# A change to a kernel

A Trainium2 kernel in raw Bass. Each change is traced through the code before it is run; then its result is given, and at the end why.

## The inputs

From the reference program:

~~~python
D_MODEL = 1024
BATCH = 1
SEQ = 256
DEPTH = 1
N_HEADS = 8
HEAD_DIM = 64
ATTN_WIDTH = N_HEADS * HEAD_DIM
ROPE_THETA = 10000.0
MOBA_BLOCK = 256
MOBA_TOPK = 3
Q_CHUNK = 64
SSM_GROUP_SIZE = 16
SSM_GROUPS = 32
SSM_WIDTH = SSM_GROUPS * SSM_GROUP_SIZE
SSM_STATE = 64
DT_MIN = 0.001
DT_MAX = 0.1
IN_WIDTH = SSM_WIDTH + 3 * ATTN_WIDTH + 2 * D_MODEL
N_EXPERTS = 32
TOP_K = 4
D_FF = D_MODEL
SWIGLU_ALPHA = 1.702
SWIGLU_LIMIT = 7.0
MOE_BLOCK = 128
NORM_EPS = 1e-6
NEG_INF = -1e30
DEPTH_2 = 2
NEG_INF_2 = -1e30
TINY = 1e-30
D_FF_2 = 2816
Q_BLOCK = 128
MLA_HEADS = 8
MLA_NOPE = 64
MLA_ROPE = 32
MLA_V = 64
MLA_Q_LORA = 256
MLA_KV_LORA = 128
GLA_HEADS = 4
GLA_DK = 64
GLA_DV = 128
GLA_GATE_RANK = 16
GLA_GATE_TAU = 16.0
GLA_CHUNK = 64
NSA_HEADS = 16
NSA_KV_GROUPS = 4
NSA_HEAD_DIM = 64
NSA_CMP_LEN = 32
NSA_CMP_STRIDE = 16
NSA_CMP_HIDDEN = 128
NSA_SEL_LEN = 64
NSA_TOP_N = 16
NSA_WINDOW = 512
NSA_Q_BLOCK = 64
NSA_FORCE_SCORE = 1e4
HY_IN = sum(HY_SPLITS)
def setup_inputs(seed=0):
    out = dict(first_inputs(seed))
    for name, value in second_inputs(seed + 1).items():
        if name != "x":
            out[name + "_2"] = value
    return out
def setup_inputs(seed=0):
    import zlib
    import numpy as np
    out = dict(_drawn_inputs(seed))
    spreads = {}
    factors = {'ffn_post_g': 3.179,
     'ssm_lam_re': 200.0,
     'b_gate': 8.0,
     'b_up': 8.0,
     'b_down': 8.0,
     'ffn_norm_2': 3.745,
     'mix_norm_2': 3.271,
     'mla_q_norm_2': 8.0,
     'mla_kv_norm_2': 8.0,
     'gla_b_a_2': 3.35,
     'gla_out_norm_2': 7.688,
     'nsa_pos_k_2': 21.42,
     'final_norm_2': 22.846,
     'nsa_pos_v_2': 23.142,
     'ssm_c_re': 4.657}
    for name, (base, spread) in spreads.items():
        noise = np.random.default_rng([zlib.crc32(name.encode()), seed]).standard_normal(out[name].shape)
        drawn = base * np.exp(spread * noise) if base else spread * noise
        out[name] = jnp.asarray(drawn.astype(out[name].dtype))
    for name, factor in factors.items():
        out[name] = (out[name] * factor).astype(out[name].dtype)
    return out
~~~

## The kernel

This version passes the check below. Parts that the changes do not touch are left out, as marked.

~~~python
from contextlib import ExitStack
import numpy as np
import concourse.bass as bass
from concourse import mybir
F32 = mybir.dt.float32
I32 = mybir.dt.int32
ALU = mybir.AluOpType
ACT = mybir.ActivationFunctionType
AX_X = mybir.AxisListType.X
P = 128
S = 256
TT = S // P
D = 1024
KT = D // P
# ... lines 15 to 17 left out
E = 32
TOP_K = 4
DFF = 1024
DFF2 = 2816
STEP_COLS = 256
STEP_TILES = STEP_COLS // P
# ... lines 24 to 29 stand in the diff
SSM_G, SSM_C, SSM_N = 32, 16, 64
SSM_W = SSM_G * SSM_C
SSM_TILES = SSM_G * SSM_N // P
SSM_Q = 4
HEADS, HD = 8, 64
# ... lines 35 to 37 left out
GLA_H, GLA_DK, GLA_DV, GLA_RANK, GLA_TAU, CHUNK = 4, 64, 128, 16, 16.0, 64
NCH = S // CHUNK
NSA_H, NSA_G = 16, 4
CMP_LEN, CMP_STRIDE, CMP_HID = 32, 16, 128
N_CMP = (S - CMP_LEN) // CMP_STRIDE + 1
SLOT = STEP_WIDTH
# ... lines 44 to 50 left out
TURN = 6.283185
PARAMS = [("c", KT), ("lam_re", SSM_TILES), ("lam_im", SSM_TILES), ("log_dt", SSM_TILES), ("d_skip", SSM_W // P),
# ... lines 53 to 59 stand in the diff
          ("e", 4, "inv_freq_64", 32)]
def offsets(table):
    at, out = 0, {}
# ... lines 63 to 66 left out
PARAM_AT, PARAM_W = offsets(PARAMS)
CONST_AT, CONST_W = offsets(CONSTS)
ANGLE_AT, ANGLE_W = offsets([(n, w) for n, _, _, w in ANGLES])
ADA_COLS = 768
ADA_UNITS = 16
ADA_N = ADA_COLS // 2
HYA = Q_LORA + KV_LORA + MLA_ROPE + GLA_RANK
SIGNALS = """small_loaded rows_loaded step_dve step_act step_pool phase_end
 cond_sig cond_ready ada_ready ada_act ada_dve
 sumsq meansq root xn_ready xT_ready hT_act hT_dve x_ready
 proj_ready proj_act proj_dve rope_dve rope_pool
 ssm_prep_act ssm_prep_dve trig_arg trig_done table_free bu_ready bu_read rotated ssm_y_ready ssm_y_read gelu_in gelu_done glu_ready glu_sig ys_ready
# ... lines 79 to 86 stand in the diff
 out_ready out_read final_loaded stored arena_free""".split()
class Steps:
    def __init__(self, engine, sem):
        self.engine, self.sem, self.n = engine, sem, 0
    def mark(self, instruction):
        instruction.then_inc(self.sem, 1)
        self.n += 1
        return instruction
    def wait(self):
        self.engine.wait_ge(self.sem, self.n)
class Item:
    def __init__(self, src, width, slot, free, landed):
        self.src, self.width, self.slot, self.free, self.landed = src, width, slot, free, landed
class Unit:
    def __init__(self, kind, first, last, at, dv, gate=None, q=None, k=None, v=None, p=None, out=None):
        self.kind, self.first, self.last, self.at, self.dv, self.gate = kind, first, last, at, dv, gate
# ... lines 103 to 110 stand in the diff
        nonlocal turn
        slot = turn % 3
        turn += 1
        landed[slot] += 16
        plan[name] = Item(src, width, slot, freed[slot], landed[slot])
        order.append(plan[name])
        freed[slot] = done
# ... lines 118 to 124 left out
    for j in range(4):
        item(f"merge{j}", ("merge", j), SLOT, (sig["merge_ready"], 2 * j + 2))
# ... lines 127 to 140 stand in the diff
    for j in range(4):
        item(f"hy{j}", ("hy_in", j), HYA * KT if j == 0 else 4096, (sig["proj_ready"], 8 + 2 * j + 2))
# ... lines 143 to 148 left out
        item(f"nsa{j}", ("nsa_in", j), 4096, (sig["proj_ready"], 16 + 2 * j + 2))
    item("nsa_c", ("nsa_c", 0), 4096 + 384 + 128, (sig["cmp_kv"], 2))
# ... lines 151 to 157 stand in the diff
def con(k, name, a=None, b=None):
    lo, hi = CONST_AT[name]
    return k["consts"][:, lo + (a or 0):(lo + b if b is not None else hi)]
# ... lines 161 to 164 left out
def end_phase(k, eng, n):
    eng.drain().then_inc(k["sig"]["phase_end"], 1)
    eng.wait_ge(k["sig"]["phase_end"], 4 * n)
def ada_scalar(k, act):
    s = k["sig"]
    act.wait_ge(s["small_loaded"], 64)
    act.activation(k["cond"][:, 0:KT], par(k, "c"), ACT.Sigmoid).then_inc(s["cond_sig"], 1)
    for u in range(0, ADA_UNITS, 2):
        act.wait_ge(s["ada_ready"], u + 1)
        act.activation(k["rows"][:, u * ADA_N:(u + 1) * ADA_N], k["ps"][u % 4][:, 0:ADA_N], ACT.Copy).then_inc(s["ada_act"], 1)
def ada_vector(k, dve):
# ... lines 176 to 178 left out
    k["vs"].mark(dve.tensor_tensor(k["cond"][:, KT:2 * KT], k["cond"][:, 0:KT], par(k, "c"), ALU.mult))
    k["vs"].mark(dve.memset(k["one_row"][:, :], 1.0))
# ... lines 181 to 188 stand in the diff
    dve.wait_ge(s["ada_dve"], 8)
# ... lines 190 to 195 left out
            k["vs"].mark(dve.scalar_tensor_tensor(out=r, in0=r, scalar=1.0, in1=g, op0=ALU.add, op1=ALU.mult))
        else:
            k["vs"].mark(dve.tensor_tensor(r, r, g, ALU.mult))
    k["vs"].wait()
    dve.drain().then_inc(s["x_ready"], 1)
def ada_tensor(k, pe):
# ... lines 202 to 204 left out
    for u in range(ADA_UNITS):
        j, half = divmod(u, 2)
        it = k["plan"][f"ada{j}"]
        if half == 0:
            pe.wait_ge(k["landed"][it.slot], it.landed)
        if u >= 4:
            pe.wait_ge(s["ada_act"] if u % 2 == 0 else s["ada_dve"], (u - 4) // 2 + 1)
        bank = k["ps"][u % 4][:, 0:ADA_N]
        pe.matmul(bank, k["one_row"][0:1, :], k["ada_b"][0:1, u * ADA_N:(u + 1) * ADA_N], start=True, stop=False)
        for kt in range(KT):
            at = kt * ADA_COLS + half * ADA_N
# ... lines 216 to 219 left out
    vs = k["vs"]
# ... lines 221 to 224 left out
        lo, hi = ANGLE_AT[name]
# ... lines 226 to 236 left out
        vs.mark(dve.scalar_tensor_tensor(out=ang, in0=turns, scalar=-part, in1=ang, op0=ALU.mult, op1=ALU.add))
# ... lines 238 to 252 left out
def norm_scalar(k, act, i, gain):
# ... lines 254 to 259 left out
    for b in range(2):
        act.wait_ge(s["xT_ready"], 4 * i + b + 1)
        for kk in range(2):
            kt = 2 * b + kk
            src = k["ps"][b][:, kk * S:(kk + 1) * S]
            if gain is None:
                ins = act.activation(k["hT"][:, kt, :], src, ACT.Copy)
            else:
                ins = act.activation(k["hT"][:, kt, :], src, ACT.Copy, scale=gain[:, kt:kt + 1])
# ... lines 269 to 271 left out
    vs = k["vs"]
# ... lines 273 to 280 left out
            dve.tensor_scalar(k["xn"][:, t, :], k["x"][:, t, :], r, None, ALU.mult).then_inc(s["xn_ready"], 1)
        else:
            g, sh = rows
            vs.mark(dve.scalar_tensor_tensor(out=k["xn"][:, t, :], in0=k["x"][:, t, :], scalar=r, in1=g, op0=ALU.mult, op1=ALU.mult))
            vs.wait()
            dve.tensor_tensor(k["xn"][:, t, :], k["xn"][:, t, :], sh, ALU.add).then_inc(s["xn_ready"], 1)
# ... lines 287 to 289 left out
            ins = dve.tensor_copy(k["hT"][:, 2 * b:2 * b + 2, :].rearrange("p a b -> p (a b)"), k["ps"][b][:, :])
# ... lines 291 to 293 left out
                ins = dve.tensor_scalar(k["hT"][:, kt, :], k["ps"][b][:, kk * S:(kk + 1) * S], gain[:, kt:kt + 1], None, ALU.mult)
# ... lines 295 to 326 left out
        bank = k["ps"][u % 4][:, 0:d.shape[1]]
# ... lines 328 to 336 left out
        for ff in range(2):
# ... lines 338 to 346 left out
    lo, hi = src[:, :, 0:half], src[:, :, half:2 * half]
# ... lines 348 to 356 left out
    lo, hi = ANGLE_AT[name]
    return table[0:p, lo:hi]
def ssm_prep_vector(k, dve):
    s, vs, w = k["sig"], k["vs"], k["ssm_small"]
# ... lines 361 to 431 left out
    time = spread(con(k, "time"), SSM_Q)
# ... lines 433 to 437 left out
        lo = spread_last(k["ssm_small"][:, 7 * n + q * SSM_Q:7 * n + (q + 1) * SSM_Q], S)
# ... lines 439 to 466 left out
    s, vs = k["sig"], k["vs"]
# ... lines 468 to 503 left out
    lo = PARAM_AT["d_skip"][0]
# ... lines 505 to 539 left out
        for ff in range(2):
# ... lines 541 to 562 left out
        k["vs"].mark(dve.tensor_tensor(y, y, k["ssm_sig"][:, b, :], ALU.mult))
# ... lines 564 to 570 left out
        for src, n, col in pieces:
# ... lines 572 to 581 left out
        src = k["ps"][b % 4][0:n, 0:cols]
# ... lines 583 to 610 left out
        bank = k["ps"][u.full % 2]
# ... lines 612 to 616 left out
        bank = k["ps"][2 + u.all % 2]
# ... lines 618 to 648 left out
    s, vs = k["sig"], k["vs"]
# ... lines 650 to 686 left out
        for t, (lo, hi) in enumerate(((0, P), (P, 3 * P))):
# ... lines 688 to 707 left out
        lo = HD * (h % 2)
# ... lines 709 to 718 left out
        lo = MLA_V * (h % 2)
# ... lines 720 to 729 left out
        lo, g = HD * (h % 2), h // (NSA_H // NSA_G)
# ... lines 731 to 743 left out
def merge_tensor(k, pe):
    s = k["sig"]
    pe.wait_ge(s["o_copied"], HEADS)
    for m in range(4):
# ... lines 748 to 750 left out
        for ff in range(2):
# ... lines 752 to 754 left out
            gate, branch = k["ps"][2 * (u % 2)], k["ps"][2 * (u % 2) + 1]
            for g in range(2):
                for kt in range(KT):
                    at = (g * KT + kt) * 256 + ff * P
                    pe.matmul(gate[:, g * S:(g + 1) * S], w[:, at:at + P], k["hT"][:, kt, :], start=kt == 0, stop=kt == KT - 1)
                for kt in range(4):
                    at = 4096 + (g * 4 + kt) * 256 + ff * P
# ... lines 762 to 772 left out
    s, vs = k["sig"], k["vs"]
# ... lines 774 to 776 left out
        vs.mark(dve.tensor_tensor(m, m, k["ps"][2 * (u % 2) + 1][:, :], ALU.mult))
        vs.wait()
        dve.tensor_tensor(k["catT"][:, u, :], m[:, 0:S], m[:, S:2 * S], ALU.add).then_inc(s["merged"], 1)
def out_tensor(k, pe, names, base, src):
    s = k["sig"]
    for half, name in enumerate(names):
        it = k["plan"][name]
        pe.wait_ge(k["landed"][it.slot], it.landed)
        for t in range(TT):
            bank = k["ps"][4 + 2 * half + t]
# ... lines 787 to 789 left out
def post_norm_scalar(k, act, sem, sem_at, src, done, base):
    s = k["sig"]
    for u in range(4):
        if sem is not None:
            act.wait_ge(sem, sem_at[u])
        half, t = divmod(u, 2)
# ... lines 796 to 799 left out
def post_norm_vector(k, dve, src, done, base, row):
    s, vs = k["sig"], k["vs"]
# ... lines 802 to 804 left out
    dve.tensor_scalar(k["ss"][:, 2:4], k["ss"][:, 0:2], 1.0 / D, EPS, ALU.mult, ALU.add).then_inc(s["post_mean"], 1)
    dve.wait_ge(s["post_root"], base + 1)
    vs.mark(dve.reciprocal(k["ss"][:, 4:6], k["ss"][:, 2:4]))
    vs.wait()
    for u in range(4):
        half, t = divmod(u, 2)
        g = k["rows"][:, row * D + half * 512:row * D + (half + 1) * 512]
        x = k["x"][:, t, half * 512:(half + 1) * 512]
        vs.mark(dve.scalar_tensor_tensor(out=k["fold"][:, :], in0=src(half, t), scalar=k["ss"][:, 4 + t:5 + t], in1=g, op0=ALU.mult, op1=ALU.mult))
# ... lines 814 to 816 left out
    dve.drain().then_inc(s["x_ready"], 1)
def router_tensor(k, pe):
    s = k["sig"]
    lo = PARAM_AT["router_w"][0]
    for t in range(TT):
# ... lines 822 to 827 stand in the diff
    mm.then_inc(s["weights_T"], 1)
    pe.wait_ge(s["weights_T_done"], 1)
    pe.wait_ge(s["tie_loaded"], 32)
    for half in range(2):
        for t in range(TT):
            mm = pe.matmul(k["ps"][2 * half + t][:, :], k["wT"][0:E, t * P:(t + 1) * P], k["b_down"][0:E, half * 512:(half + 1) * 512], start=True, stop=True)
    mm.then_inc(s["y_init"], 1)
def router_vector(k, dve):
    s, vs = k["sig"], k["vs"]
    dve.wait_ge(s["router_ready"], 1)
    lg = k["logits"]
    for t in range(TT):
        vs.mark(dve.tensor_tensor(lg[:, t, :], k["ps"][4][:, t * E:(t + 1) * E], par(k, "router_b"), ALU.add))
# ... lines 841 to 844 left out
    dve.tensor_scalar(k["stat"][:, 0, 2:4], k["stat"][:, 0, 0:2], -1.0, None, ALU.mult).then_inc(s["router_in"], 1)
    dve.wait_ge(s["tie_loaded"], 32)
    for t in range(TT):
        mine, other = spread_last(lg[:, t, :], E), spread(lg[:, t, :], E)
        vs.mark(dve.tensor_tensor(k["rank_eq"][:, :, :], other, mine, ALU.is_equal))
        vs.mark(dve.tensor_tensor(k["rank_gt"][:, :, :], other, mine, ALU.is_gt))
        vs.wait()
        vs.mark(dve.tensor_tensor(k["rank_eq"][:, :, :], k["rank_eq"][:, :, :], k["tie"][:, :, :], ALU.mult))
        vs.wait()
        vs.mark(dve.tensor_tensor(k["rank_gt"][:, :, :], k["rank_gt"][:, :, :], k["rank_eq"][:, :, :], ALU.add))
# ... lines 855 to 860 stand in the diff
    vs.wait()
# ... lines 862 to 866 left out
    for t in range(TT):
# ... lines 868 to 879 stand in the diff
    for t in range(TT):
        act.activation(k["wexp"][:, t, :], k["logits"][:, t, :], ACT.Exp, bias=k["stat"][:, 0, 2 + t:3 + t]).then_inc(s["router_exp"], 1)
def gate_up(k, pe, n, slot, parity, landed):
    s = k["sig"]
    w = k["ring"][slot]
    pe.wait_ge(k["landed"][slot], landed)
    pe.wait_ge(s["gu_drained"], n + 1)
    for g in range(2):
        bank = k["ps"][2 * parity + g]
        for ff in range(STEP_TILES):
            for kt in range(KT):
                at = g * STEP_GATE + kt * STEP_COLS + ff * P
                mm = pe.matmul(bank[:, ff * S:(ff + 1) * S], w[:, at:at + P], k["hT"][:, kt, :], start=kt == 0, stop=kt == KT - 1)
    mm.then_inc(s["gu_ready"], 1)
def down(k, pe, n, slot, parity, first, last):
    s = k["sig"]
    w = k["ring"][slot]
    pe.wait_ge(s["act_ready"], n + 2)
    for ff in range(STEP_TILES):
        for t in range(TT):
            for half in range(2):
                at = 2 * STEP_GATE + ff * D + half * 512
# ... lines 902 to 983 stand in the diff
    gu(0)
    for m in range(FFN_STEPS):
        if m + 1 < FFN_STEPS:
            gu(m + 1)
# ... lines 988 to 1000 stand in the diff
        dve.drain().then_inc(s["gu_drained"], 1)
    dve.wait_ge(s["down_done"], 2 + base + FFN_STEPS)
    for u in range(4):
        half, t = divmod(u, 2)
        x = k["x"][:, t, half * 512:(half + 1) * 512]
        vs.mark(dve.scalar_tensor_tensor(out=x, in0=k["ps"][4 + u][:, :], scalar=0.5, in1=x, op0=ALU.mult, op1=ALU.add))
    vs.wait()
# ... lines 1008 to 1014 stand in the diff
        if m >= 1:
            act.wait_ge(s["act_ready"], n + 1)
        act.activation(k["sg"][:, :], k["ps"][2 * (n % 2)][:, :], ACT.Sigmoid).then_inc(s["sig_ready"], 1)
def add_out_vector(k, dve, base):
    s, vs = k["sig"], k["vs"]
    for u in range(4):
        half, t = divmod(u, 2)
        dve.wait_ge(s["out_ready"], base + u + 1)
        x = k["x"][:, t, half * 512:(half + 1) * 512]
        vs.mark(dve.tensor_tensor(x, x, k["ps"][4 + u][:, :], ALU.add))
    vs.wait()
    dve.drain().then_inc(s["x_ready"], 1)
# ... lines 1027 to 1032 left out
        for c, (lo, w) in enumerate(((0, Q_LORA), (Q_LORA, KV_LORA))):
# ... lines 1034 to 1038 left out
    s, vs = k["sig"], k["vs"]
# ... lines 1040 to 1046 left out
        for c, (lo, w) in enumerate(((0, Q_LORA), (Q_LORA, KV_LORA))):
# ... lines 1048 to 1053 left out
    lo = PARAM_AT["q_norm"][0]
# ... lines 1055 to 1060 left out
def lora_tensor(k, pe):
# ... lines 1062 to 1065 left out
    for t in range(TT):
        for i in range(4):
# ... lines 1068 to 1074 left out
            else:
                at = 2 * 768 + (i - 2) * 512
# ... lines 1077 to 1113 left out
    at = (2 * t + h // 2) * P
# ... lines 1115 to 1119 left out
        mm = pe.matmul(k["ps"][6][:, c * S:(c + 1) * S], k["params"][0:GLA_RANK, wa + c * P:wa + (c + 1) * P], k["gaT"][0:GLA_RANK, :], start=True, stop=True)
# ... lines 1121 to 1127 left out
        lo = 64 * hh
# ... lines 1129 to 1157 left out
    s, vs = k["sig"], k["vs"]
# ... lines 1159 to 1162 left out
        vs.mark(dve.tensor_scalar(z[:, c, :], k["ps"][6][:, c * S:(c + 1) * S], k["params"][:, ba + c:ba + c + 1], None, ALU.add))
# ... lines 1164 to 1179 left out
        last = b[:, :, CHUNK - 1:CHUNK].to_broadcast([P, NCH, CHUNK])
# ... lines 1181 to 1259 left out
def cmp_tensor(k, pe):
# ... lines 1261 to 1265 left out
        for kt in range(KT):
# ... lines 1267 to 1270 left out
        lo = 64 * c
# ... lines 1272 to 1283 left out
        mm = pe.transpose(k["ps"][4][:, g * N_CMP:(g + 1) * N_CMP], k["kcmp"][0:N_CMP, g, :, :].rearrange("p a b -> p (a b)"), con(k, "ident")[0:N_CMP, 0:N_CMP])
# ... lines 1285 to 1287 left out
    for odd in range(2):
        for n in range(NSA_H):
            t, h = n // 8, n % 8 * 2 + odd
            lo, g = HD * odd, h // (NSA_H // NSA_G)
            at = n * N_CMP
# ... lines 1293 to 1295 left out
    s, vs = k["sig"], k["vs"]
# ... lines 1297 to 1317 left out
    add, one = con(k, "cmp_add"), con(k, "cmp_one")
# ... lines 1319 to 1345 left out
def cmp_scalar(k, act):
    s = k["sig"]
    act.wait_ge(s["gate_in"], 1)
    act.activation(k["gates"][:, :, :].rearrange("p a b -> p (a b)"), k["ps"][6][:, 0:96], ACT.Sigmoid).then_inc(s["gate_sig"], 1)
    for c in range(2):
        act.wait_ge(s["cmp_h"], c + 1)
        act.activation(k["hidT"][:, c, :], k["ps"][4 + c][:, 0:NSA_G * N_CMP], ACT.Sigmoid).then_inc(s["cmp_sig"], 1)
# ... lines 1353 to 1355 left out
def program(nc, src, out):
    ctx = ExitStack()
    with ctx:
        def sem(name):
# ... lines 1360 to 1367 stand in the diff
            k[name] = t
            return t
        ring = [place(ctx, f"slot{i}", [P, SLOT]) for i in range(3)]
# ... lines 1371 to 1375 left out
        work = place(ctx, "work", [P, 2560])
# ... lines 1377 to 1427 left out
        first = dict(k)
        moe = ExitStack()
# ... lines 1430 to 1432 left out
        place(moe, "rank_eq", [P, E, E])
        place(moe, "rank_gt", [P, E, E])
# ... lines 1435 to 1444 stand in the diff
            target[name] = stack.enter_context(nc.sbuf_tensor(f"{name}_{'h' if target is second else 'n'}", shape, F32))
# ... lines 1446 to 1476 left out
        last = ExitStack()
# ... lines 1478 to 1482 left out
        lo = PARAM_AT["ffn_g"][0]
        for q in range(4):
            gain["ffn", q] = k["params"][:, lo + q * KT:lo + (q + 1) * KT]
        lo = PARAM_AT["mix_g"][0]
# ... lines 1487 to 1489 left out
        qk_jobs = [[(k["xn"][:, t, (2 * b + c) * P:(2 * b + c + 1) * P], P, (2 * c + t) * P) for c in range(2) for t in range(TT)] for b in range(4)]
# ... lines 1491 to 1497 stand in the diff
                for it in items:
                    if it.free is not None:
                        sp.wait_ge(*it.free)
# ... lines 1501 to 1507 stand in the diff
            sp.wait_ge(k["sig"]["stored"], 16)
        @block.scalar
        def _(act):
# ... lines 1511 to 1513 left out
            act.dma_start(k["params"][:, :], src["params"]).then_inc(s["small_loaded"], 16)
            act.dma_start(k["consts"][:, :], src["consts"]).then_inc(s["small_loaded"], 16)
            act.dma_start(k["posi"][:, :], src["pos"]).then_inc(s["small_loaded"], 16)
# ... lines 1517 to 1522 stand in the diff
            norm_scalar(f, act, 0, None)
            end_phase(k, act, 1)
            act.wait_ge(s["proj_ready"], 1)
            act.activation(f["uT"][:, 0:2, :].rearrange("p a b -> p (a b)"), k["ps"][0][:, :], ACT.Copy).then_inc(s["proj_act"], 1)
# ... lines 1527 to 1534 left out
            act.dma_start(f["tie"][:, :, :], src["tie"]).then_inc(s["tie_loaded"], 16)
# ... lines 1536 to 1543 stand in the diff
            ffn_scalar(k, act, 0)
# ... lines 1545 to 1575 left out
        def _(dve):
            s = k["sig"]
            for each in (k, f, second, third):
                each["vs"] = Steps(dve, s["step_dve"]) if each is k else k["vs"]
# ... lines 1580 to 1582 left out
            dve.drain().then_inc(s["ssm_prep_dve"], 1)
# ... lines 1584 to 1591 left out
            dve.drain().then_inc(s["rope_dve"], 1)
# ... lines 1593 to 1599 left out
            end_phase(k, dve, 3)
# ... lines 1601 to 1607 stand in the diff
            ffn_vector(k, dve, 0)
# ... lines 1609 to 1638 left out
            dve.tensor_scalar(k["ss"][:, 2:4], k["ss"][:, 0:2], 1.0 / D, EPS, ALU.mult, ALU.add).then_inc(s["meansq"], 1)
# ... lines 1640 to 1643 left out
            for t in range(TT):
                dve.scalar_tensor_tensor(out=k["xn"][:, t, :], in0=k["x"][:, t, :], scalar=k["ss"][:, 4 + t:5 + t], in1=k["final_row"][:, :], op0=ALU.mult, op1=ALU.mult)\
                   .then_inc(s["xn_ready"], 1)
# ... lines 1647 to 1653 stand in the diff
            u_tensor(f, pe)
            project_tensor(f, pe, ["w_qkv0", "w_qkv1", "w_qkv2"], 2, [512] * 3, k["hT"], KT, 0)
# ... lines 1656 to 1664 left out
            out_tensor(f, pe, ["w_out0", "w_out1"], 0, f["catT"])
# ... lines 1666 to 1672 stand in the diff
            norm_tensor(k, pe, 3)
            project_tensor(second, pe, [f"hy{j}" for j in range(4)], 8, [HYA, 512, 512, 512], k["hT"], KT, 8)
# ... lines 1675 to 1699 left out
            project_tensor(third, pe, [f"nsa{j}" for j in range(5)], 16, [512] * 5, k["hT"], KT, 16)
# ... lines 1701 to 1755 left out
def column_items(w, cols):
    return np.stack([flat(by_tile(w[:, a:a + cols])) for a in range(0, w.shape[1], cols)])
def constants():
# ... lines 1759 to 1764 stand in the diff
    c["inv_freq_32"] = np.broadcast_to(np.power(np.float32(10000.0), -np.arange(16, dtype=np.float32) / np.float32(16)), (P, 16))
    c["time"] = np.broadcast_to(np.arange(S, dtype=np.float32), (P, S))
# ... lines 1767 to 1774 left out
    tie = np.broadcast_to((e[None, :] < e[:, None]).astype(np.float32), (P, E, E))
    return np.ascontiguousarray(packed), np.ascontiguousarray(tie)
def layout(a):
# ... lines 1778 to 1793 left out
    b_gu = np.stack([w["b_gate"].reshape(E, KT, P), w["b_up"].reshape(E, KT, P)], axis=2)
    params = {
# ... lines 1796 to 1821 left out
    arr["moe"] = np.concatenate([ffn_steps(w["w_gate"][e], w["w_up"][e], w["w_down"][e]) for e in range(E)])
# ... lines 1823 to 1843 left out
def kernel(**inputs):
# ... lines 1845 to 1848 left out
    src = {n: nc.dram_tensor(f"in_{n}", v.shape, mybir.dt.from_np(v.dtype), kind="ExternalInput").ap() for n, v in arrays.items()}
# ... lines 1850 to 1853 left out
~~~

## The check

Each version is built for the chip and then run in the instruction-level simulator with its race detector on. The run must end, and the outputs must be finite and agree with the reference within bounds. A version can fail by a data race, a semaphore race, a deadlock, NaN or inf, wrong values, a read of memory that it has not written, or a refusal by the build. The simulator fills memory that was never written with NaN and refuses most reads of bytes that still belong to an earlier tile.

## Change 1, to the kernel above

~~~diff
--- before.py
+++ after.py
@@ -24,6 +24,7 @@
 STEP_GATE = KT * STEP_COLS
 STEP_WIDTH = 2 * STEP_GATE + STEP_TILES * D
 MOE_STEPS = DFF // STEP_COLS
+MOE_SLOTS = P
 FFN_STEPS = DFF2 // STEP_COLS
 ALPHA = 1.702
 LIMIT = 7.0
@@ -53,7 +54,7 @@
           ("router_b", E), ("ffn_g", 4 * KT), ("mix_g", 2 * KT), ("q_norm", Q_LORA // P), ("kv_norm", 1),
           ("b_a", 2), ("out_norm", GLA_DV), ("w_a2", GLA_H * GLA_DK), ("pos_kv", CMP_LEN),
           ("ct_re", SSM_TILES * 32), ("ct_im", SSM_TILES * 32), ("router_w", KT * E), ("b_gu", E * 16)]
-CONSTS = [("ident", P), ("causal", 3 * P), ("inv_freq_64", 32), ("inv_freq_32", 16), ("time", S),
+CONSTS = [("ident", P), ("causal", 3 * P), ("before", P), ("inv_freq_64", 32), ("inv_freq_32", 16), ("time", S),
           ("gla_mask", P), ("gla_keep", S), ("cmp_add", TT * N_CMP), ("cmp_one", TT * N_CMP)]
 ANGLES = [("a0", 0, "inv_freq_64", 32), ("a1", 1, "inv_freq_64", 32), ("b0", 2, "inv_freq_64", 32),
           ("b1", 3, "inv_freq_64", 32), ("m0", 2, "inv_freq_32", 16), ("m1", 3, "inv_freq_32", 16),
@@ -79,8 +80,9 @@
  heads_T heads_T_act heads_T_dve score_ready masked negmax exp_done p_norm pT_ready pT_copied o_ready o_copied
  merge_ready merge_sig merged
  mix_square moe_square post_mean post_root
- router_ready router_exp router_in weights_ready weights_T weights_T_done y_init tie_loaded
- gu_ready gu_drained gate_ready sig_ready swi_step act_ready down_done y_drained
+ router_ready router_exp router_in weights_ready weights_T weights_T_done y_init y_kept tie_loaded chosen places_ready flag_ready
+ moe_ones moe_xe moe_xe_read moe_wT moe_wT_read moe_gu moe_gu_read moe_gate moe_sig moe_step moe_act moe_down moe_y_read moe_share moe_added moe_tensor_done moe_done
+ gu_ready gu_drained sig_ready swi_step act_ready down_done
  angles_ready lora_ready lora_act lora_dve lora_sq lora_mean lora_root lora_n mla_dve mla_pool
  gla_pre gla_abs gla_soft gla_arg gla_exp gla_ready gla_kdec gla_kdec_read gla_kv gla_state gla_A gla_A_read gla_o gla_sq gla_mean gla_root gla_silu gla_out
  nsa_dve nsa_pool gate_in gate_sig cmp_blk cmp_h cmp_sig cmp_hid cmp_kv cmp_k cmp_kT cmp_kT_read cmp_score cmp_arg cmp_exp cmp_p
@@ -103,8 +105,8 @@
         self.q, self.k, self.v, self.p, self.out = q, k, v, p, out
         self.all = self.full = self.head = None
 def plan_ring(sig):
-    freed = [None] * 4
-    landed = [0] * 4
+    freed = [None] * 3
+    landed = [0] * 3
     plan, order = {}, []
     turn = 0
     def item(name, src, width, done):
@@ -127,14 +129,12 @@
     for j in range(2):
         item(f"w_out{j}", ("w_out", j), 4096, (sig["out_ready"], 2 * j + 2))
     before = list(order)
-    moe = Item("moe", SLOT, None, [freed[0], freed[1], freed[2], (sig["arena_free"], 1)], [x + 16 for x in landed])
-    for s in range(4):
-        landed[s] += 16 * E
-        freed[s] = (sig["down_done"], 2 + 4 * (E - 1) + s + 1)
+    moe_free = [freed[0], freed[1], freed[2], (sig["arena_free"], 1)]
+    freed = [(sig["moe_tensor_done"], 1)] * 4
     order.clear()
     turn = 0
     def ffn(q):
-        base = 2 + E * MOE_STEPS + FFN_STEPS * q
+        base = 2 + FFN_STEPS * q
         for m in range(FFN_STEPS):
             item(f"ffn{q}_{m}", ("ffn", q * FFN_STEPS + m), SLOT, (sig["down_done"], base + m + 1))
     ffn(0)
@@ -151,7 +151,7 @@
     for j in range(2):
         item(f"nsa_out{j}", ("nsa_out", j), 4096, (sig["out_ready"], 8 + 2 * j + 2))
     ffn(3)
-    return plan, before, moe, order
+    return plan, before, moe_free, order
 def par(k, name, a=None, b=None):
     lo, hi = PARAM_AT[name]
     return k["params"][:, lo + (a or 0):(lo + b if b is not None else hi)]
@@ -181,8 +181,8 @@
     k["vs"].mark(dve.memset(k["quarter"][:, :], float(np.float32(TURN * 0.25))))
     k["vs"].wait()
     dve.tensor_copy(k["cond_wide"][:, :, :], spread_last(k["cond"][:, KT:2 * KT], P)).then_inc(s["cond_ready"], 1)
-    dve.drain().then_inc(s["gu_drained"], 2)
-    dve.drain().then_inc(s["act_ready"], 1)
+    for name, ahead in (("gu_drained", 2), ("act_ready", 1), ("moe_gu_read", 2), ("moe_act", 1), ("moe_added", 4)):
+        dve.drain().then_inc(s[name], ahead)
     for u in range(1, ADA_UNITS, 2):
         dve.wait_ge(s["ada_ready"], u + 1)
         dve.tensor_copy(k["rows"][:, u * ADA_N:(u + 1) * ADA_N], k["ps"][u % 4][:, 0:ADA_N]).then_inc(s["ada_dve"], 1)
@@ -822,6 +822,14 @@
         for kt in range(KT):
             mm = pe.matmul(k["ps"][4][:, t * E:(t + 1) * E], k["hT"][:, kt, t * P:(t + 1) * P], k["params"][:, lo + kt * E:lo + (kt + 1) * E], start=kt == 0, stop=kt == KT - 1)
     mm.then_inc(s["router_ready"], 1)
+    pe.wait_ge(s["chosen"], 1)
+    bank = k["ps"][6]
+    pe.matmul(bank[:, 0:E], con(k, "before"), k["chosen"][:, 0, :], start=True, stop=True)
+    pe.matmul(bank[:, E:2 * E], con(k, "before"), k["chosen"][:, 1, :], start=True, stop=False)
+    pe.matmul(bank[:, E:2 * E], k["one_row"][:, :], k["chosen"][:, 0, :], start=False, stop=True)
+    for t in range(TT):
+        mm = pe.matmul(bank[:, 2 * E:3 * E], k["one_row"][:, :], k["chosen"][:, t, :], start=t == 0, stop=t == TT - 1)
+    mm.then_inc(s["places_ready"], 1)
     pe.wait_ge(s["weights_ready"], 1)
     for t in range(TT):
         mm = pe.transpose(k["ps"][5][0:E, t * P:(t + 1) * P], k["wtok"][:, t, :], con(k, "ident"))
@@ -855,6 +863,7 @@
         vs.wait()
         vs.mark(dve.tensor_reduce(k["rank"][:, t, :], k["rank_gt"][:, :, :], AX_X, ALU.add))
         vs.wait()
+    dve.tensor_scalar(k["chosen"][:, :, :], k["rank"][:, :, :], TOP_K - 0.5, None, ALU.is_lt).then_inc(s["chosen"], 1)
     dve.wait_ge(s["router_exp"], 2)
     for t in range(TT):
         vs.mark(dve.scalar_tensor_tensor(out=k["wtok"][:, t, :], in0=k["rank"][:, t, :], scalar=TOP_K - 0.5, in1=k["wexp"][:, t, :], op0=ALU.is_lt, op1=ALU.mult))
@@ -868,12 +877,21 @@
         vs.mark(dve.tensor_scalar(k["wtok"][:, t, :], k["wtok"][:, t, :], k["stat"][:, 0, 6 + t:7 + t], None, ALU.mult))
     vs.wait()
     dve.drain().then_inc(s["weights_ready"], 1)
+    dve.wait_ge(s["places_ready"], 1)
+    for t in range(TT):
+        vs.mark(dve.scalar_tensor_tensor(out=k["place"][:, t, :], in0=k["ps"][6][:, t * E:(t + 1) * E], scalar=1.0, in1=k["chosen"][:, t, :], op0=ALU.add, op1=ALU.mult))
+    vs.mark(dve.tensor_reduce(k["most"][:, 0:1], k["ps"][6][:, 2 * E:3 * E], AX_X, ALU.max))
+    vs.wait()
+    for t in range(TT):
+        vs.mark(dve.tensor_scalar(k["place"][:, t, :], k["place"][:, t, :], 1.0, None, ALU.subtract))
+    dve.tensor_scalar(k["crowded"][:, :], k["most"][:, 0:1], MOE_SLOTS + 0.5, None, ALU.is_gt).then_inc(s["flag_ready"], 1)
+    vs.wait()
     dve.wait_ge(s["weights_T"], 1)
     dve.tensor_copy(k["wT"][0:E, :], k["ps"][5][0:E, 0:S]).then_inc(s["weights_T_done"], 1)
     dve.wait_ge(s["y_init"], 1)
     for half in range(2):
         for t in range(TT):
-            dve.tensor_copy(k["xn"][:, t, half * 512:(half + 1) * 512], k["ps"][2 * half + t][:, :]).then_inc(s["y_drained"], 1)
+            dve.tensor_copy(k["total"][:, t, half * 512:(half + 1) * 512], k["ps"][2 * half + t][:, :]).then_inc(s["y_kept"], 1)
 def router_scalar(k, act):
     s = k["sig"]
     act.wait_ge(s["router_in"], 1)
@@ -902,82 +920,205 @@
                 mm = pe.matmul(k["ps"][4 + 2 * half + t][:, :], k["act"][:, parity, ff, t * P:(t + 1) * P], w[:, at:at + 512],
                                start=first and ff == 0, stop=last and ff == STEP_TILES - 1)
     mm.then_inc(s["down_done"], 1)
-def moe_tensor(k, pe):
-    s = k["sig"]
-    base = k["moe"].landed
-    def gu(e, i):
-        gate_up(k, pe, 4 * e + i, i, i % 2, base[i] + 16 * e)
-    def dn(e, i):
+def crowded(k, eng):
+    eng.wait_ge(k["sig"]["flag_ready"], 1)
+    return eng.value_load(k["crowded"][0:1, 0:1], min_val=0, max_val=1)
+def sweeps(k, eng, sweep):
+    sweep(k, eng, 0)
+    flag = crowded(k, eng)
+    with eng.If(flag > 0):
+        sweep(k, eng, 1)
+def moe_tensor(k, pe, again):
+    s = k["sig"]
+    def gather(e):
+        c = e + E * again
+        pe.wait_ge(s["moe_ones"], c + 1)
+        pe.wait_ge(s["moe_xe_read"], 2 * c + 2)
+        for kt in range(KT):
+            for t in range(TT):
+                mm = pe.matmul(k["ps"][4 + kt // 4][:, kt % 4 * P:(kt % 4 + 1) * P], k["xn"][:, t, kt * P:(kt + 1) * P], k["ones"][:, t, :], start=t == 0, stop=t == TT - 1)
+        mm.then_inc(s["moe_xe"], 1)
+    def turn_weights(e):
+        c = e + E * again
+        pe.wait_ge(s["moe_added"], 4 * c + 4)
+        for t in range(TT):
+            mm = pe.transpose(k["ps"][6][:, t * P:(t + 1) * P], k["share"][:, t, :], con(k, "ident"))
+        mm.then_inc(s["moe_wT"], 1)
+    def bring_back(e, t):
+        c = e + E * again
+        if t == 0:
+            pe.wait_ge(s["moe_wT_read"], c + 1)
+            pe.wait_ge(s["moe_y_read"], 2 * c + 4)
+        pe.wait_ge(s["moe_added"], 4 * c + 4 + 2 * t)
+        for half in range(2):
+            mm = pe.matmul(k["ps"][6 + half][:, :], k["shareT"][:, t * P:(t + 1) * P], k["y"][:, half * 512:(half + 1) * 512], start=True, stop=True)
+        mm.then_inc(s["moe_share"], 1)
+    def gate_up_step(e, i):
+        c, n = e + E * again, 4 * (e + E * again) + i
         if i == 0:
-            pe.wait_ge(s["y_drained"], 4 * e + 4)
-        down(k, pe, 4 * e + i, i, i % 2, i == 0, i == MOE_STEPS - 1)
-    pe.wait_ge(s["y_drained"], 4)
-    gu(0, 0)
-    with pe.Fori(0, E - 1) as e:
-        for i in range(MOE_STEPS):
-            if i + 1 < MOE_STEPS:
-                gu(e, i + 1)
-            else:
-                gu(e + 1, 0)
-            dn(e, i)
+            pe.wait_ge(s["moe_xe_read"], 2 * c + 4)
+        pe.wait_ge(k["moe_landed"][i], 16 * (c + 1))
+        pe.wait_ge(s["moe_gu_read"], n + 1)
+        for g in range(2):
+            for ff in range(STEP_TILES):
+                for kt in range(KT):
+                    at = g * STEP_GATE + kt * STEP_COLS + ff * P
+                    mm = pe.matmul(k["ps"][i % 2][:, (2 * g + ff) * P:(2 * g + ff + 1) * P], k["ring"][i][:, at:at + P], k["xeT"][:, kt, :], start=kt == 0, stop=kt == KT - 1)
+        mm.then_inc(s["moe_gu"], 1)
+    def down_step(e, i):
+        c, n = e + E * again, 4 * (e + E * again) + i
+        if i == 0:
+            pe.wait_ge(s["moe_y_read"], 2 * c + 2)
+        pe.wait_ge(s["moe_act"], n + 2)
+        for ff in range(STEP_TILES):
+            for half in range(2):
+                at = 2 * STEP_GATE + ff * D + half * 512
+                mm = pe.matmul(k["ps"][2 + half][:, :], k["moe_hid"][:, i % 2, ff * P:(ff + 1) * P], k["ring"][i][:, at:at + 512],
+                               start=i == 0 and ff == 0, stop=i == MOE_STEPS - 1 and ff == STEP_TILES - 1)
+        mm.then_inc(s["moe_down"], 1)
+    def expert(e, first=False, last=False):
+        gate_up_step(e, 1)
+        down_step(e, 0)
+        if not first:
+            bring_back(e - 1, 0)
+        gate_up_step(e, 2)
+        if not first:
+            bring_back(e - 1, 1)
+        down_step(e, 1)
+        gate_up_step(e, 3)
+        if not last:
+            gather(e + 1)
+        turn_weights(e)
+        down_step(e, 2)
+        if not last:
+            gate_up_step(e + 1, 0)
+        down_step(e, 3)
+    gather(0)
+    gate_up_step(0, 0)
+    expert(0, first=True)
+    with pe.Fori(1, E - 1) as e:
+        expert(e)
+    expert(E - 1, last=True)
+    bring_back(E - 1, 0)
+    bring_back(E - 1, 1)
+def moe_vector(k, dve, again):
+    s = k["sig"]
+    lo = PARAM_AT["b_gu"][0]
+    slots = con(k, "time", MOE_SLOTS * again, MOE_SLOTS * again + MOE_SLOTS)
+    def place_tokens(e):
+        c = e + E * again
+        dve.wait_ge(s["moe_xe"], c + 1)
+        for t in range(TT):
+            ins = dve.tensor_scalar(k["ones"][:, t, :], slots, k["place"][:, t, bass.ds(e, 1)], None, ALU.is_equal)
+        ins.then_inc(s["moe_ones"], 1)
+    def weigh_tokens(e):
+        c = e + E * again
+        dve.wait_ge(s["moe_wT"], c + 1)
+        for t in range(TT):
+            ins = dve.tensor_scalar(k["share"][:, t, :], slots, k["place"][:, t, bass.ds(e, 1)], k["wtok"][:, t, bass.ds(e, 1)], ALU.is_equal, ALU.mult)
+        ins.then_inc(s["moe_step"], 1)
+    def swiglu(e, i):
+        n = 4 * (e + E * again) + i
+        steps = 2 * n + e + E * again
+        bank = k["ps"][i % 2]
+        dve.wait_ge(s["moe_gu"], n + 1)
+        dve.wait_ge(s["moe_act"], n + 1)
+        for ff in range(STEP_TILES):
+            cols, b = slice(ff * P, (ff + 1) * P), lo + e * 16 + (i * STEP_TILES + ff) * 2
+            ins = dve.tensor_scalar(k["moe_gate"][:, cols], bank[:, cols], k["params"][:, bass.ds(b, 1)], LIMIT, ALU.add, ALU.min)
+        ins.then_inc(s["moe_gate"], 1)
+        for ff in range(STEP_TILES):
+            cols, b = slice(ff * P, (ff + 1) * P), lo + e * 16 + (i * STEP_TILES + ff) * 2 + 1
+            ins = dve.tensor_scalar(k["moe_up"][:, cols], bank[:, 2 * P + ff * P:2 * P + (ff + 1) * P], k["params"][:, bass.ds(b, 1)], LIMIT, ALU.add, ALU.min)
+        ins.then_inc(s["moe_gu_read"], 1)
+        dve.wait_ge(s["moe_gu_read"], n + 3)
+        dve.tensor_scalar(k["moe_up"][:, :], k["moe_up"][:, :], -LIMIT, 1.0, ALU.max, ALU.add).then_inc(s["moe_step"], 1)
+        dve.wait_ge(s["moe_sig"], n + 1)
+        dve.tensor_tensor(k["moe_sg"][:, :], k["moe_sg"][:, :], k["moe_gate"][:, :], ALU.mult).then_inc(s["moe_step"], 1)
+        dve.wait_ge(s["moe_step"], steps + 2 + (1 if i == 3 else 0))
+        dve.wait_ge(s["moe_down"], n + 1)
+        dve.tensor_tensor(k["moe_hid"][:, i % 2, :], k["moe_sg"][:, :], k["moe_up"][:, :], ALU.mult).then_inc(s["moe_act"], 1)
+    def add(e, t):
+        c = e + E * again
+        dve.wait_ge(s["moe_share"], 2 * c + t + 1)
+        dve.wait_ge(s["moe_added"], 4 * c + 2 * t + 4)
+        for half in range(2):
+            total = k["total"][:, t, half * 512:(half + 1) * 512]
+            dve.tensor_tensor(total, total, k["ps"][6 + half][:, :], ALU.add).then_inc(s["moe_added"], 1)
+    def expert(e, first=False, last=False):
+        swiglu(e, 1)
+        if not first:
+            add(e - 1, 0)
+        swiglu(e, 2)
+        if not first:
+            add(e - 1, 1)
+        if not last:
+            place_tokens(e + 1)
+        weigh_tokens(e)
+        swiglu(e, 3)
+        if not last:
+            swiglu(e + 1, 0)
+    place_tokens(0)
+    swiglu(0, 0)
+    expert(0, first=True)
+    with dve.Fori(1, E - 1) as e:
+        expert(e)
+    expert(E - 1, last=True)
+    add(E - 1, 0)
+    add(E - 1, 1)
+def moe_scalar(k, act, again):
+    s = k["sig"]
+    def gathered(e):
+        c = e + E * again
+        act.wait_ge(s["moe_xe"], c + 2)
+        for b in range(2):
+            act.activation(k["xeT"][:, 4 * b:4 * b + 4, :].rearrange("p a b -> p (a b)"), k["ps"][4 + b][:, :], ACT.Copy).then_inc(s["moe_xe_read"], 1)
+    def sigmoid(e, i):
+        n = 4 * (e + E * again) + i
+        act.wait_ge(s["moe_gate"], n + 1)
+        act.activation(k["moe_sg"][:, :], k["moe_gate"][:, :], ACT.Sigmoid, scale=ALPHA).then_inc(s["moe_sig"], 1)
+    def results(e):
+        c = e + E * again
+        act.wait_ge(s["moe_down"], 4 * c + 6)
+        if not (again == 0 and isinstance(e, int) and e == 0):
+            act.wait_ge(s["moe_share"], 2 * c)
+        for half in range(2):
+            act.activation(k["y"][:, half * 512:(half + 1) * 512], k["ps"][2 + half][:, :], ACT.Copy).then_inc(s["moe_y_read"], 1)
+    def expert(e, first=False, last=False):
+        if not first:
+            results(e - 1)
+        sigmoid(e, 1)
+        sigmoid(e, 2)
+        sigmoid(e, 3)
+        if not last:
+            gathered(e + 1)
+        act.wait_ge(s["moe_wT"], e + E * again + 2)
+        act.activation(k["shareT"][:, :], k["ps"][6][:, 0:S], ACT.Copy).then_inc(s["moe_wT_read"], 1)
+        if not last:
+            sigmoid(e + 1, 0)
+    gathered(0)
+    sigmoid(0, 0)
+    expert(0, first=True)
+    with act.Fori(1, E - 1) as e:
+        expert(e)
+    expert(E - 1, last=True)
+    results(E - 1)
+def moe_sync(k, sp, again):
+    s = k["sig"]
+    def load(e, i):
+        sp.dma_start(k["ring"][i][:, :], k["src"]["moe"][bass.ds(4 * e + i, 1), :, :].rearrange("o p n -> (o p) n")).then_inc(k["moe_landed"][i], 16)
     for i in range(MOE_STEPS):
-        if i + 1 < MOE_STEPS:
-            gu(E - 1, i + 1)
-        dn(E - 1, i)
-def moe_vector(k, dve):
-    s = k["sig"]
-    lo = PARAM_AT["b_gu"][0]
-    with dve.Fori(0, E) as e:
-        for i in range(MOE_STEPS):
-            n = 4 * e + i
-            par_ = i % 2
-            dve.wait_ge(s["gu_ready"], n + 1)
-            dve.wait_ge(s["act_ready"], n + 1)
-            for ff in range(STEP_TILES):
-                b = lo + e * 16 + (i * STEP_TILES + ff) * 2
-                cols = slice(ff * S, (ff + 1) * S)
-                gate = dve.tensor_scalar(k["gate"][:, cols], k["ps"][2 * par_][:, cols], k["params"][:, bass.ds(b, 1)], LIMIT, ALU.add, ALU.min)
-                if ff == STEP_TILES - 1:
-                    gate.then_inc(s["gate_ready"], 1)
-            for ff in range(STEP_TILES):
-                b = lo + e * 16 + (i * STEP_TILES + ff) * 2 + 1
-                cols = slice(ff * S, (ff + 1) * S)
-                up = dve.tensor_scalar(k["up"][:, cols], k["ps"][2 * par_ + 1][:, cols], k["params"][:, bass.ds(b, 1)], LIMIT, ALU.add, ALU.min)
-                if ff == STEP_TILES - 1:
-                    up.then_inc(s["gu_drained"], 1)
-            dve.wait_ge(s["gu_drained"], n + 3)
-            dve.tensor_scalar(k["up"][:, :], k["up"][:, :], -LIMIT, 1.0, ALU.max, ALU.add).then_inc(s["swi_step"], 1)
-            dve.wait_ge(s["sig_ready"], n + 1)
-            dve.tensor_tensor(k["sg"][:, :], k["sg"][:, :], k["gate"][:, :], ALU.mult).then_inc(s["swi_step"], 1)
-            dve.wait_ge(s["swi_step"], 2 * n + 2)
-            dve.wait_ge(s["down_done"], n + 1)
-            dve.tensor_tensor(k["act"][:, par_, :, :].rearrange("p a b -> p (a b)"), k["sg"][:, :], k["up"][:, :], ALU.mult).then_inc(s["act_ready"], 1)
-        dve.wait_ge(s["down_done"], 4 * e + 6)
-        dve.wait_ge(s["y_drained"], 4 * e + 4)
-        for half in range(2):
-            for t in range(TT):
-                acc = k["xn"][:, t, half * 512:(half + 1) * 512]
-                dve.scalar_tensor_tensor(out=acc, in0=k["ps"][4 + 2 * half + t][:, :], scalar=k["wtok"][:, t, bass.ds(e, 1)], in1=acc,
-                                         op0=ALU.mult, op1=ALU.add).then_inc(s["y_drained"], 1)
-def moe_scalar(k, act):
-    s = k["sig"]
-    with act.Fori(0, E * MOE_STEPS) as n:
-        act.wait_ge(s["gate_ready"], n + 1)
-        act.activation(k["sg"][:, :], k["gate"][:, :], ACT.Sigmoid, scale=ALPHA).then_inc(s["sig_ready"], 1)
-def moe_sync(k, sp):
-    s = k["sig"]
-    def load(e, i):
-        sp.dma_start(k["ring"][i][:, :], k["src"]["moe"][bass.ds(4 * e + i, 1), :, :].rearrange("o p n -> (o p) n")).then_inc(k["landed"][i], 16)
-    for i in range(MOE_STEPS):
-        if k["moe"].free[i] is not None:
-            sp.wait_ge(*k["moe"].free[i])
+        if again:
+            sp.wait_ge(s["moe_down"], 4 * E + i - 1)
+        elif k["moe_free"][i] is not None:
+            sp.wait_ge(*k["moe_free"][i])
         load(0, i)
     with sp.Fori(1, E) as e:
         for i in range(MOE_STEPS):
-            sp.wait_ge(s["down_done"], 4 * e + i - 1)
+            sp.wait_ge(s["moe_down"], 4 * (e + E * again) + i - 1)
             load(e, i)
 def ffn_tensor(k, pe, q):
-    base = E * MOE_STEPS + FFN_STEPS * q
+    base = FFN_STEPS * q
     items = [k["plan"][f"ffn{q}_{m}"] for m in range(FFN_STEPS)]
     def gu(m):
         gate_up(k, pe, base + m, items[m].slot, (base + m) % 2, items[m].landed)
@@ -988,13 +1129,13 @@
         down(k, pe, base + m, items[m].slot, (base + m) % 2, m == 0, m == FFN_STEPS - 1)
 def ffn_vector(k, dve, q):
     s, vs = k["sig"], k["vs"]
-    base = E * MOE_STEPS + FFN_STEPS * q
+    base = FFN_STEPS * q
     for m in range(FFN_STEPS):
         n = base + m
         par_ = n % 2
         dve.wait_ge(s["sig_ready"], n + 1)
         dve.tensor_tensor(k["sg"][:, :], k["sg"][:, :], k["ps"][2 * par_][:, :], ALU.mult).then_inc(s["swi_step"], 1)
-        dve.wait_ge(s["swi_step"], 2 * E * MOE_STEPS + (n - E * MOE_STEPS) + 1)
+        dve.wait_ge(s["swi_step"], n + 1)
         dve.wait_ge(s["down_done"], n + 1)
         dve.tensor_tensor(k["act"][:, par_, :, :].rearrange("p a b -> p (a b)"), k["sg"][:, :], k["ps"][2 * par_ + 1][:, :], ALU.mult).then_inc(s["act_ready"], 1)
         dve.wait_ge(s["act_ready"], n + 2)
@@ -1008,7 +1149,7 @@
     dve.drain().then_inc(s["x_ready"], 1)
 def ffn_scalar(k, act, q):
     s = k["sig"]
-    base = E * MOE_STEPS + FFN_STEPS * q
+    base = FFN_STEPS * q
     for m in range(FFN_STEPS):
         n = base + m
         act.wait_ge(s["gu_ready"], n + 1)
@@ -1360,8 +1501,9 @@
             return ctx.enter_context(nc.semaphore(name))
         k = {"src": src}
         k["sig"] = {n: sem(n) for n in SIGNALS}
-        k["landed"] = [sem(f"landed{i}") for i in range(4)]
-        k["plan"], before, k["moe"], after = plan_ring(k["sig"])
+        k["landed"] = [sem(f"landed{i}") for i in range(3)]
+        k["moe_landed"] = [sem(f"moe_landed{i}") for i in range(MOE_STEPS)]
+        k["plan"], before, k["moe_free"], after = plan_ring(k["sig"])
         k["ps"] = [ctx.enter_context(nc.psum_tensor(f"bank{i}", [P, 512], F32)) for i in range(8)]
         def place(stack, name, shape, dt=F32):
             t = stack.enter_context(nc.sbuf_tensor(name, shape, dt))
@@ -1435,10 +1577,23 @@
         for name in ("logits", "rank", "wexp"):
             place(moe, name, [P, TT, E])
         place(moe, "wT", [P, S])
+        for name in ("chosen", "place"):
+            place(moe, name, [P, TT, E])
+        place(moe, "most", [P, 1])
+        place(moe, "crowded", [P, 1], I32)
+        place(moe, "ones", [P, TT, MOE_SLOTS])
+        place(moe, "share", [P, TT, MOE_SLOTS])
+        place(moe, "shareT", [P, S])
+        place(moe, "xeT", [P, KT, MOE_SLOTS])
+        place(moe, "y", [P, D])
+        k["moe_hid"] = work[:, 0:512].rearrange("p (a b) -> p a b", a=2)
+        k["moe_gate"], k["moe_sg"], k["moe_up"] = work[:, 1024:1280], work[:, 1536:1792], work[:, 2048:2304]
+        k["total"] = k["hT"][:, :, :].rearrange("p a b -> p (a b)").rearrange("p (t d) -> p t d", t=TT)
         moe.close()
         one.close()
         k["ring"] = first["ring"] = ring
-        first.update({n: k[n] for n in ("tie", "b_down", "rank_eq", "rank_gt", "logits", "rank", "wexp", "wT")})
+        first.update({n: k[n] for n in ("tie", "b_down", "rank_eq", "rank_gt", "logits", "rank", "wexp", "wT", "chosen", "place", "most", "crowded",
+                                          "ones", "share", "shareT", "xeT", "y", "moe_hid", "moe_gate", "moe_sg", "moe_up", "total")})
         hy = ExitStack()
         second = dict(k)
         def place2(stack, target, name, shape):
@@ -1491,7 +1646,7 @@
         qk_reads = [(f["qkT"][:, 2 * b:2 * b + 2, :].rearrange("p a b -> p (a b)"), P, 2 * S) for b in range(4)]
         qkv_dst = [f["qk"][:, :, 0:512], f["qk"][:, :, 512:1024], f["v"]]
         mix_bank = lambda half, t: k["ps"][4 + 2 * half + t][:, :]
-        moe_rows = lambda half, t: k["xn"][:, t, half * 512:(half + 1) * 512]
+        moe_rows = lambda half, t: f["total"][:, t, half * 512:(half + 1) * 512]
         @block.sync
         def _(sp):
             def stream(items):
@@ -1501,7 +1656,7 @@
                     name, i = it.src
                     sp.dma_start(k["ring"][it.slot][:, 0:it.width], src[name][i, :, 0:it.width]).then_inc(k["landed"][it.slot], 16)
             stream(before)
-            moe_sync(k, sp)
+            sweeps(f, sp, moe_sync)
             stream(after)
             sp.wait_ge(k["sig"]["xn_ready"], 2 * 8 + 2)
             sp.dma_start(out.rearrange("o (t p) d -> p (o t) d", p=P), k["xn"][:, :, :]).then_inc(k["sig"]["stored"], 16)
@@ -1517,6 +1672,8 @@
             act.dma_start(k["x"][:, :, :], src["x"].rearrange("o (t p) d -> p (o t) d", p=P)).then_inc(s["small_loaded"], 16)
             act.dma_start(f["ada_b"][0:1, :], src["ada_b"]).then_inc(s["rows_loaded"], 16)
             act.dma_start(f["gains"][:, :, :], src["gains"]).then_inc(s["rows_loaded"], 16)
+            for name in ("moe_xe_read", "moe_y_read"):
+                act.drain().then_inc(s[name], 2)
             ada_scalar(f, act)
             angles_scalar(f, act)
             ssm_prep_scalar(f, act)
@@ -1536,8 +1693,8 @@
             act.dma_start(f["b_down"][0:E, :], src["b_down"]).then_inc(s["tie_loaded"], 16)
             norm_scalar(f, act, 1, None)
             router_scalar(f, act)
-            moe_scalar(f, act)
-            act.wait_ge(s["y_drained"], 4 * E + 4)
+            sweeps(f, act, moe_scalar)
+            act.wait_ge(s["moe_done"], 1)
             post_norm_scalar(f, act, None, None, moe_rows, s["moe_square"], 1)
             end_phase(k, act, 4)
             norm_scalar(k, act, 2, gain["ffn", 0])
@@ -1601,7 +1758,9 @@
             dve.drain().then_inc(s["arena_free"], 1)
             norm_vector(f, dve, 1, None, (f["rows"][:, 4 * D:5 * D], f["rows"][:, 3 * D:4 * D]))
             router_vector(f, dve)
-            moe_vector(f, dve)
+            sweeps(f, dve, moe_vector)
+            dve.drain().then_inc(s["moe_done"], 1)
+            dve.wait_ge(s["moe_done"], 1)
             post_norm_vector(f, dve, moe_rows, s["moe_square"], 1, 5)
             end_phase(k, dve, 4)
             norm_vector(k, dve, 2, gain["ffn", 0])
@@ -1647,7 +1806,8 @@
         @block.tensor
         def _(pe):
             s = k["sig"]
-            pe.drain().then_inc(s["down_done"], 2)
+            for name, ahead in (("down_done", 2), ("moe_down", 2), ("moe_xe", 1), ("moe_wT", 1)):
+                pe.drain().then_inc(s[name], ahead)
             ada_tensor(f, pe)
             norm_tensor(k, pe, 0)
             end_phase(k, pe, 1)
@@ -1666,7 +1826,9 @@
             end_phase(k, pe, 3)
             norm_tensor(k, pe, 1)
             router_tensor(f, pe)
-            moe_tensor(f, pe)
+            pe.wait_ge(s["y_kept"], 4)
+            sweeps(f, pe, moe_tensor)
+            pe.drain().then_inc(s["moe_tensor_done"], 1)
             end_phase(k, pe, 4)
             norm_tensor(k, pe, 2)
             ffn_tensor(k, pe, 0)
@@ -1759,6 +1921,7 @@
     c = {}
     i, j = np.arange(P)[:, None], np.arange(P)[None, :]
     c["ident"] = (i == j).astype(np.float32)
+    c["before"] = (i < j).astype(np.float32)
     tri = np.where(j <= i, 0.0, NEG).astype(np.float32)
     c["causal"] = np.concatenate([tri, np.zeros((P, P), np.float32), tri], axis=1)
     c["inv_freq_64"] = np.broadcast_to(np.power(np.float32(10000.0), -np.arange(32, dtype=np.float32) / np.float32(32)), (P, 32))
~~~

### Trace

1. The hunks, in order.
 - Constants and `SIGNALS`: `MOE_SLOTS = 128`, a `before` constant of 128 columns, new `moe_*` semaphores; `gate_ready` and `y_drained` go.
 - `plan_ring`: three landed counts, `moe_free`, the FFN base without the MoE steps.
 - `ada_vector`: head starts for five semaphores.
 - Router: `chosen`, three count groups in bank 6, `place`, `most`, `crowded`; the initial sum goes to `total`.
 - MoE on PE, DVE, ACT and SP rewritten: gather to `xeT`, gate/up in banks 0-1, down in 2-3, gather in 4-5, `share` transposes in 6, return in 6-7; a second sweep under `If`.
 - FFN bases and `swi_step` counts.
 - Allocations in the `moe` stack, `work` views, `total` over `hT`.
 - Call sites, more head starts, `moe_done`, `moe_tensor_done`, `constants()`.

2. Ring counts. MoE loads now increment `moe_landed[i]`, so the FFN `landed` totals continue without the old `16 * E`. Slot i of expert c is reloaded after `moe_down >= 4c + i - 1`. With head start 2, down step 4(c-1)+i leaves 2+4(c-1)+i+1 = 4c+i-1. This also holds for c = 32, as `4 * E + i - 1`. FFN loads wait on `moe_tensor_done`, set by a PE drain after the sweeps. The list `[(…)] * 4` has one unused entry.

3. FFN counts. `swi_step` now receives one increment per FFN step, so `n + 1` is right. `gu_drained` starts at 2, `act_ready` at 1 and `down_done` at 2, and n starts at 0. Step 2 needs `down_done >= 3`, which is step 0's down. Dropping 128 steps leaves parity unchanged.

4. Router counts. `lhsT.T @ rhs` with `before[i, j] = (i < j)` gives the exclusive count. Tile 1 adds tile 0's total through `one_row`. The three groups in bank 6 run one after another, so a later `start=True` clearing the bank's bits does not break a finished group. `(count + 1) * chosen - 1` gives -1 or a slot. `one_row`'s allocation is left out; its use as `[0:1, :]` beside a full memset is compatible with 128 partitions, but that cannot be settled here.

5. Is `total` over `hT` written while PE reads `hT`? KT*S = 2048 = TT*D, so the sizes match. The writes come after `y_init`, and PE's router matmuls precede it in PE's order, with `router_ready` already waited on by DVE. The gather reads `xn`, which is no longer overwritten. PE waits for `y_kept >= 4` before the sweep, so banks 0-3 are free and the first `add` follows the copies through PE's `moe_share`.

6. Gather chain, e = 0. `place_tokens(0)` needs `moe_xe >= 1` (head start 1), writes `ones`, and makes `moe_ones` 1. `gather(0)` needs `moe_ones >= 1` and `moe_xe_read >= 2` (head start 2), and makes `moe_xe` 2. ACT's `gathered(0)` needs 2 and raises `moe_xe_read` to 4. `gate_up_step(0, 0)` needs `2 * 0 + 4`. For e+1, `gather` follows `gate_up_step(e, 3)` on PE, so `xeT` is not overwritten under its last reader; the page on the TensorEngine in the Trainium skill says matmuls start and end in program order.

7. SwiGLU, down and the return. For n = 2, `moe_act >= 3` means step 1's product is done, so `moe_gate` and `moe_sg` are free. `moe_down >= 3` means down 0 has read that half of `moe_hid`. `results(c)` waits for 4c+6 = 2+4(c+1), and for `moe_share >= 2c`, so `y` is free. `bring_back(c, 0)` waits for `moe_wT_read >= c+1` and `moe_y_read >= 2c+4`; t = 1 waits for 4c+6 additions, that is `add(c, 0)` done. Each of these waits matches its producer.

8. Progress of a middle expert, e = 1. PE runs gu(1,1), dn(1,0), bring(0,0), gu(1,2), bring(0,1), dn(1,1), gu(1,3), gather(2), turn(1). DVE runs sw(1,1), add(0,0), sw(1,2), add(0,1), place(2), weigh(1), sw(1,3). ACT runs results(0) and then its sigmoids. bring(0,1) needs add(0,0), which needs only bring(0,0) and sw(1,1). sw(1,2) needs gu(1,2), issued ahead of bring(0,1). No cycle appears.

9. `share`. DVE writes it in `weigh_tokens`, ending `ins.then_inc(s["moe_step"], 1)`. PE reads it in `turn_weights`: `pe.transpose(..., k["share"][:, t, :], ...)`, whose only wait is `pe.wait_ge(s["moe_added"], 4 * c + 4)`. What orders the write before the read? `moe_step` is waited on only by DVE, in `swiglu`. For c = 0, `moe_added >= 4` is met by the head start alone.

10. Could an earlier wait on PE cover it indirectly? Before turn(0), PE waits in gather(1) for `moe_ones >= 2`, raised by `place_tokens(1)`. On DVE that comes just before `weigh_tokens(0)`, so it says nothing about the later instruction. `gate_up_step(0, 3)` waits for `moe_gu_read >= 4`, which is sw(0,1), earlier still. `down_step(0, 1)` waits for `moe_act >= 3`, also sw(0,1). gather(1)'s `moe_xe_read >= 4` belongs to `gathered(0)`. None follows weigh(0). The first wait that would cover it, sw(0,3)'s product through `moe_act`, comes in down(0,3), after the transposes.

11. Could the other direction hold? DVE's `moe_wT >= c + 1` protects the old `share` from being overwritten; at c = 0 it is met by the head start and does not order this write after turn(0). At the last expert there is no gather, and `moe_added >= 4c+4` ends at `add(E-2, 1)`, also before weigh(E-1) on DVE. So the read after write on `share` is unordered at every expert. At c = 0, gather(1)'s sixteen products give weigh(0) time to finish first in practice, so the values could still come out right; the Trainium skill's overview says the engines are synchronised only by semaphores.

12. Remaining places. `crowded` is written by the instruction that raises `flag_ready`, which each reading engine waits for. `place` is complete by `vs.wait()` before the sweep. Post-norm on ACT waits for `moe_done`, raised after a DVE drain. The new tiles add about 11.5 KiB to the `moe` stack; the total cannot be formed from the printed lines.

13. Weighed up: counts and progress hold, while the `share` access in `turn_weights` has no ordering on any path, from the first expert on. Stale or never-written values are possible only if PE gets ahead; the missing order is certain on every schedule. The forecast is a data race between the DVE write and the PE read of `share`.

Verdict before the run: it fails with a data race (chance of passing: 4 in 100).

### Result

The version failed with a data race.

~~~text
RaceCondition: Single-core race (core 0)
READ(share) without proper synchronization with prior op WRITE(share) which is DVE instruction #387, but this READ is only synchronized with DVE instructions through #386.
Prior Instruction I-2100 : DVE TensorScalarPtr wait:S[moe_wT]>=1 out=[dt.float32@share_set:[[256, 128], [1, 128]]] in=[dt.float32@consts_set+688:[[1388, 128], [1, 128]], dt.float32@place_set:[[64, 128], [1, 1]], dt.float32@wtok_set:[[64, 128], [1, 1]]] op0=AluOpType.is_equal reverse0=False op1=AluOpType.mult reverse1=False apply_transpose=False is_tensor_scalar_addr=False is_scalar_tensor_tensor=False is_tensor_tensor_scan=False negate_second_output=False 
Current Instruction I-5228 :  PE Matmult wait:S[moe_added]>=4 out=[dt.float32@bank6_set:[[512, 128], [1, 128]]] in=[dt.float32@consts_set:[[1388, 128], [1, 128]], dt.float32@share_set:[[256, 128], [1, 128]]] start_tensor_calc=True stop_tensor_calc=True is_transpose=True tile_size=(128, 128) tile_position=(0, 0) 
~~~

## Trying a fix

Step 9 found this fault. READ(share) is the Matmult of turn_weights, whose S[moe_added]>=4 is the head start alone; the WRITE, DVE #387, is weigh_tokens(0) with S[moe_wT]>=1. PE's knowledge ends at #386. A repair must carry that write's completion to PE, once per expert.

~~~diff
--- before.py
+++ after.py
@@ -83,5 +83,5 @@
  router_ready router_exp router_in weights_ready weights_T weights_T_done y_init y_kept tie_loaded chosen places_ready flag_ready
  moe_ones moe_xe moe_xe_read moe_wT moe_wT_read moe_gu moe_gu_read moe_gate moe_sig moe_step moe_act moe_down moe_y_read moe_share moe_added moe_tensor_done moe_done
- gu_ready gu_drained sig_ready swi_step act_ready down_done
+ moe_weighed gu_ready gu_drained sig_ready swi_step act_ready down_done
  angles_ready lora_ready lora_act lora_dve lora_sq lora_mean lora_root lora_n mla_dve mla_pool
  gla_pre gla_abs gla_soft gla_arg gla_exp gla_ready gla_kdec gla_kdec_read gla_kv gla_state gla_A gla_A_read gla_o gla_sq gla_mean gla_root gla_silu gla_out
@@ -942,4 +942,5 @@
         c = e + E * again
         pe.wait_ge(s["moe_added"], 4 * c + 4)
+        pe.wait_ge(s["moe_weighed"], c + 1)
         for t in range(TT):
             mm = pe.transpose(k["ps"][6][:, t * P:(t + 1) * P], k["share"][:, t, :], con(k, "ident"))
@@ -1017,8 +1018,7 @@
         for t in range(TT):
             ins = dve.tensor_scalar(k["share"][:, t, :], slots, k["place"][:, t, bass.ds(e, 1)], k["wtok"][:, t, bass.ds(e, 1)], ALU.is_equal, ALU.mult)
-        ins.then_inc(s["moe_step"], 1)
+        ins.then_inc(s["moe_weighed"], 1)
     def swiglu(e, i):
         n = 4 * (e + E * again) + i
-        steps = 2 * n + e + E * again
         bank = k["ps"][i % 2]
         dve.wait_ge(s["moe_gu"], n + 1)
@@ -1036,5 +1036,5 @@
         dve.wait_ge(s["moe_sig"], n + 1)
         dve.tensor_tensor(k["moe_sg"][:, :], k["moe_sg"][:, :], k["moe_gate"][:, :], ALU.mult).then_inc(s["moe_step"], 1)
-        dve.wait_ge(s["moe_step"], steps + 2 + (1 if i == 3 else 0))
+        dve.wait_ge(s["moe_step"], 2 * n + 2)
         dve.wait_ge(s["moe_down"], n + 1)
         dve.tensor_tensor(k["moe_hid"][:, i % 2, :], k["moe_sg"][:, :], k["moe_up"][:, :], ALU.mult).then_inc(s["moe_act"], 1)
~~~

weigh_tokens(c) raises moe_weighed to c + 1, and its next increment waits for turn_weights(c) through moe_wT. moe_step now gets two increments per SwiGLU step, so 2 * n + 2 is exact. weigh_tokens(c) needs only PE work issued before turn_weights(c), so no cycle forms. The risks are the semaphore total, which one name enlarges, and a second fault hidden so far in the sweeps or the branch. The other printed hand-overs count correctly, so a pass is likelier. Chance of passing: 80 in 100.

The patched version passed the check.

The run confirms that the printed race is gone and that the count `2 * n + 2` is accepted; the patched version was not run on a chip. The patch cures the fault: `turn_weights` waits for the write it reads. It gives up one more semaphore and the transposes' freedom to start early. By the printed counts, a PE wait for `moe_step` at `9 * c + 7` could do the same without a new name (not run).

## Why change 1 failed

A count orders a read only if it cannot be reached before the write has completed. The rule comes from the message and from the Trainium skill's overview: engines synchronise only through semaphores, and unsynchronised access to the same memory is a real hazard.

Before the change there was no `share`: DVE applied `wtok` itself while adding to `xn`, and the tile that it did hand to PE, `act`, was covered by `act_ready`. A chip could transpose stale or unwritten `share` (not run).

The trace in hindsight. The forecast was right. Steps 9 and 10 decided it: step 9 found that PE's wait is met by the head start of 4, and step 10 showed that PE's latest tie to DVE is the end of `place_tokens(1)`, just before the write.

One detail of step 10 is false: the first PE wait that covers the write is not the one in down(0,3) but an earlier one, in `gate_up_step(1, 0)`. Its `moe_xe_read >= 6` needs `gathered(1)`, which ACT runs after `sigmoid(0, 3)`, and that sigmoid waits for a `moe_gate` count that DVE raises after weigh(0). This wait too comes after the transposes, so the forecast stands.

Two doubts rested on left-out lines: the shape of `one_row` in step 4 and the space total in step 12. The patched version keeps both unchanged, so the build and the simulator accept them.

To carry over. When a tile is newly passed from one engine to another, check that the reader waits, directly or through a chain of waits, on a count that cannot be reached before the last write has completed; a wait that a head start or an instruction issued before the write can meet does not order the read.
